# A change to a kernel

A Trainium2 kernel in raw Bass for eight cores. Each change is traced through the code before it is run; then its result is given, and at the end why.

## The inputs

From the reference program:

~~~python
D_MODEL = 1024
BATCH = 8
SEQ = 2048
DEPTH = 1
CHUNK = 64
HEAD_DIM = 64
D_FF = 2816
EPS = 1e-6
NEG_INF = -1e30
H_A = 8
KV_A = 2
G_A = H_A // KV_A
WINDOW_A = 128
BACK_A = WINDOW_A // CHUNK
H_B = 8
BACK_B = 8
REL_CLIP = 128
N_REL = 2 * REL_CLIP + 1
QA = H_A * HEAD_DIM
KVA = KV_A * HEAD_DIM
QB = H_B * HEAD_DIM
D_IN = QA + 2 * KVA + 3 * QB
SPLITS = (QA, QA + KVA, QA + 2 * KVA, QA + 2 * KVA + QB, QA + 2 * KVA + 2 * QB)
D_MIX = QA + QB
N_MOD = 9
kernel_name = "hybrid_chunk_causal_swa_sink_relbias_macaron"
def setup_inputs(seed: int = 0) -> dict:
    key = jax.random.key(seed)
    ks = jax.random.split(key, 32)
    f32 = jnp.float32
    def w(k, shape, fan_in, mult=1.0):
        return jax.random.normal(k, shape, f32) * (mult * fan_in ** -0.5)
    def gain(k, n):
        return 1.0 + 0.05 * jax.random.normal(k, (DEPTH, n), f32)
    def bias(k, n):
        return 0.02 * jax.random.normal(k, (DEPTH, n), f32)
    return {
        "x": jax.random.normal(ks[0], (BATCH, SEQ, D_MODEL), f32),
        "c": jax.random.normal(ks[1], (BATCH, D_MODEL), f32),
        "w_ada": w(ks[2], (DEPTH, D_MODEL, N_MOD * D_MODEL), D_MODEL, 0.3),
        "b_ada": bias(ks[3], N_MOD * D_MODEL),
        "g_pre_ffn1": gain(ks[4], D_MODEL),
        "w_gate1": w(ks[5], (DEPTH, D_MODEL, D_FF), D_MODEL),
        "w_up1": w(ks[6], (DEPTH, D_MODEL, D_FF), D_MODEL),
        "w_down1": w(ks[7], (DEPTH, D_FF, D_MODEL), D_FF),
        "g_post_ffn1": gain(ks[8], D_MODEL),
        "g_pre_mix": gain(ks[9], D_MODEL),
        "w_in": w(ks[10], (DEPTH, D_MODEL, D_IN), D_MODEL),
        "b_in": bias(ks[11], D_IN),
        "sinks_a": jax.random.normal(ks[12], (DEPTH, H_A), f32),
        "rel_bias_b": 0.5 * jax.random.normal(ks[13], (DEPTH, H_B, N_REL), f32),
        "g_grp_a": gain(ks[14], QA),
        "g_grp_b": gain(ks[15], QB),
        "w_out": w(ks[16], (DEPTH, D_MIX, D_MODEL), D_MIX),
        "b_out": bias(ks[17], D_MODEL),
        "g_post_mix": gain(ks[18], D_MODEL),
        "g_pre_ffn2": gain(ks[19], D_MODEL),
        "w_gate2": w(ks[20], (DEPTH, D_MODEL, D_FF), D_MODEL),
        "w_up2": w(ks[21], (DEPTH, D_MODEL, D_FF), D_MODEL),
        "w_down2": w(ks[22], (DEPTH, D_FF, D_MODEL), D_FF),
        "g_post_ffn2": gain(ks[23], D_MODEL),
    }
~~~

## The kernel

This version passes the check below. Parts that the changes do not touch are left out, as marked.

~~~python
import numpy as np
import concourse.bass as bass
import concourse.mybir as mybir
from contextlib import ExitStack
from concourse.bass_utils import run_bass_kernel_spmd
F32 = mybir.dt.float32
BF16 = mybir.dt.bfloat16
AF = mybir.ActivationFunctionType
ALU = mybir.AluOpType
D = 1024
SEQ = 2048
DFF = 2816
NJ = DFF // 128
TPH = 8
NFIRST = 7
EPS = 1e-6
class Tally:
    def __init__(self):
        self.now = {}
        self.value = {}
    def up(self, name, key, by):
        self.now[name] = self.now.get(name, 0) + by
        self.value[(name,) + key] = self.now[name]
class Dry:
    def then_inc(self, *a):
        return self
    def emit(self, *a, **k):
        return self
# ... lines 29 to 31 left out
    def __init__(self, engine, sems):
        self.engine = engine
        self.sems = sems
        self.seen = {}
    def wait_ge(self, name, value):
        if self.engine is not None and self.seen.get(name, 0) < value:
            self.seen[name] = value
            self.engine.wait_ge(self.sems[name], value)
def _win_perm():
    QA0, KA0, VA0, QB0, KB0, VB0 = 0, 512, 640, 768, 1280, 1792
    idx = []
    for g in range(4):
        for kv in range(2):
            h = kv * 4 + g
            idx += list(range(QA0 + h * 64, QA0 + (h + 1) * 64))
    idx += list(range(QB0, QB0 + 512)) + list(range(KB0, KB0 + 512)) + list(range(VB0, VB0 + 512))
    idx += list(range(KA0, KA0 + 128)) + list(range(VA0, VA0 + 128))
    return np.array(idx, dtype=np.int64)
HORDER = [0, 2, 4, 6, 1, 3, 5, 7]
# ... lines 51 to 66 left out
def build_nc(stage=3, dbg=False):
    nc = bass.Bass("TRN2", target_bir_lowering=False)
    def din(name, shape, dt=F32):
        return nc.dram_tensor(name, list(shape), dt, kind="ExternalInput")
# ... lines 71 to 90 left out
    out_d = nc.dram_tensor("out", [SEQ, D], F32, kind="ExternalOutput").ap()
    ggd = nc.dram_tensor("gg_rows", [3, 8, 128], F32, kind="Internal").ap()
    es = ExitStack()
    def sb(name, shape, dt):
        return es.enter_context(nc.sbuf_tensor(name, list(shape), dt))
    X = sb("X", [128, TPH, D], F32)
    HT = sb("HT", [128, 8, 1024], BF16)
    R1 = sb("R1", [128, 11264], F32)
    R2 = sb("R2", [128, 11264], F32)
    RING = sb("RING", [128, 3, 8, 512], BF16)
    KAP = sb("KAP", [128, 512], BF16)
    KBP = sb("KBP", [128, 4, 512], BF16)
    VAP = sb("VAP", [128, 4, 130], BF16)
    VBP = sb("VBP", [128, 4, 520], BF16)
    GG = sb("GG", [128, 1024], F32)
    EA = sb("EA", [128, 2, 8, 128], BF16)
    EB = sb("EB", [128, 2, 8, 128], BF16)
    FAR = sb("FAR", [128, 16], F32)
    XH = sb("XH", [128, 2, 1024], F32)
    SG = sb("SG", [128, 2, 512], F32)
    COLA = sb("COLA", [128, 80], F32)
    COLB = sb("COLB", [128, 69], F32)
    MODT = COLA[:, 0:72]
    ADOT = sb("ADOT", [128, 72], F32)
    GMOD = sb("GMOD", [128, 3, 8], F32)
    IDENT = sb("IDENT", [128, 128], F32)
    IDENTB = sb("IDENTB", [128, 128], BF16)
    YB = sb("YB", [128, 1024], BF16)
    GC = sb("GC", [128, 8], F32)
    SC = sb("SC", [128, 8], BF16)
    NHALF = sb("NHALF", [128, 2], F32)
    EXPS = sb("EXPS", [128, 16], F32)
    EPSC = sb("EPSC", [128, 1], F32)
    SINK = sb("SINK", [128, 8], F32)
    ST = sb("ST", [128, 128], F32)
    BHL = sb("BHL", [128, 1664], BF16)
    ONES = sb("ONES", [128, 128], BF16)
    PSALL = es.enter_context(nc.psum_tensor("psall", [128, 8, 512], F32))
    PS = [PSALL[:, i, :] for i in range(8)]
    PSB = PSALL[:].bitcast(BF16)
    GT = YB[0:8, 0:256].bitcast(F32)
    SCB = KBP[:, 0:2, :].rearrange("p a b -> p (a b)")
    SCW = KBP[:, 2:4, :].rearrange("p a (b m) -> p (a b) m", m=128)
    JNK = SG[:].bitcast(BF16)[:, 0, :]
    HTB = HT[:].rearrange("p k t -> p (k t)")
    HTF = HTB.bitcast(F32)
    VECA = HTF[0:80, 3072:3200]
    VECB = HTF[0:69, 3200:3328]
    BROW0 = HTF[0:1, 0:1664]
    BLO0 = HTB[0:1, 4096:4096 + 1664]
    XHB = XH[:].bitcast(BF16)
    R1b = R1[:].bitcast(BF16)
    R2b = R2[:].bitcast(BF16)
    RINGF = RING[:].bitcast(F32).rearrange("p s k c -> p s (k c)")
    SG1B = SG[:].bitcast(BF16)[:, 1, :]
    XBUF = [XHB[:, 0, 0:1024], XHB[:, 1, 0:1024], YB[:], SG1B]
    WOUT = R1b[:, 14336:22528].rearrange("p (i k c) -> p i k c", i=2, c=512)
    ADAB = [R1b[:, a:a + 4096].rearrange("p (k c) -> p k c", c=512) for a in (3072, 11264, 7168, 18432)]
    AT = R1b.rearrange("p (b j t) -> p b j t", b=2, t=512)
    WD = R2b.rearrange("p (j t) -> p j t", t=1024)
    QAT = R2b[:, 0:4096].rearrange("p (g t) -> p g t", t=1024)
    QBT = R2b[:, 4096:8192].rearrange("p (g t) -> p g t", t=1024)
    KBT = R2b[:, 8192:12288].rearrange("p (g t) -> p g t", t=1024)
    KAT = R2b[:, 12288:13312]
    VA = R2b[:, 13312:14352].rearrange("p (t e) -> p t e", e=130)
    VB = R2b[:, 14352:18512].rearrange("p (t e) -> p t e", e=520)
    PT = [R1b[:, 11264 + i * 1024:12288 + i * 1024] for i in range(3)]
    PT += [R2b[:, 18512 + i * 1024:19536 + i * 1024] for i in range(3)]
    NPT = 5
    C_PSQ, C_PR, C_FSQ, C_FR, C_ON, C_OR, C_DEN, C_SQRT = 0, 16, 24, 32, 40, 56, 72, 104
# ... lines 161 to 163 left out
    def done(name, *key):
        tallies[live[0]].up(name, key, 1)
        return sems.get(name), 1
    def landed(name, *key):
        tallies[live[0]].up(name, key, 16)
        return sems.get(name), 16
    def at(name, *key):
        return name, tallies[0].value[(name,) + key] if live[0] else 0
    def gu_order(n):
        o = [(g, jj, 0) for g in range(n) for jj in range(2)] + [(g, jj, 1) for g in range(n) for jj in range(2)]
        return o + [(g, jj, tb) for g in range(n, 11) for jj in range(2) for tb in range(2)]
# ... lines 175 to 177 left out
    ORDER = [[gu_order(7), rest], [gu_order(2), rest]]
    def made(hf, f, j, tb):
        g, jj = divmod(j, 2)
        if f == 1 and tb == 0 and g < NFIRST + 3:
            return "part_u", hf, g, jj
        if f == 1 and tb == 1 and g < NFIRST:
            g += 11
        return "mul", hf, f, ORDER[hf][f].index((g, jj, tb))
# ... lines 186 to 188 left out
    def add(item, slot=None):
        if slot is None:
            slot = cycle[0]
            cycle[0] = (slot + 1) % 3
        ring.append(item)
        slot_of[item] = slot
        before_in_slot[item] = holder.get(slot)
        holder[slot] = item
    for hf in range(2):
# ... lines 198 to 215 left out
    def rbuf(slot):
        if slot < 3:
            return RING[:, slot, :, :]
        if slot >= 8:
            return ADAB[slot - 6]
        return R2b[:, (slot - 3) * 4096:(slot - 2) * 4096].rearrange("p (k c) -> p k c", c=512)
    def in_ring(item):
        return "ring%d" % slot_of[item], item
    def by_dma(hf, s, t):
        return hf == 1 and s < 2 and t < TPH - 1
    def xbuf_of(s, t):
        return t % 2 if s else 2 + t % 2
    def turned(hf, s, t):
        return ("flip%d" % xbuf_of(s, t) if by_dma(hf, s, t) else "turned"), hf, s, t
    def evac(hf, i, g, tb):
        n = {0: 1, 1: 5, 2: 9, 4: 0}[i] + g + 13 * tb
        return ("evac_a" if n % 2 == 0 else "evac_d"), hf, i, g, tb
    TRIO = ((0, QAT, 48, "qa"), (1, QBT, 52, "qb"), (2, KBT, 56, "kb"))
    LATE_PARTS = 14
    def weighted(kind, ko):
        return kind == "A" or ko >= -1
    class Plan:
        def __init__(self, hf):
            self.pairs, self.first = [], []
            for m in range(TPH):
                M = hf * TPH + m
                self.first.append(len(self.pairs))
                self.pairs += [(m, "A", ko) for ko in (-1, 0) if M + ko >= 0]
                self.pairs += [(m, "B", ko) for ko in (-4, -3, -2, -1, 0) if M + ko >= 0]
            self.n = len(self.pairs)
            self.first.append(self.n)
            self.place, self.tenant, turn, holder = [], [], 0, {}
            for s, (m, kind, ko) in enumerate(self.pairs):
                i = NPT if ko == -4 else turn % NPT
                turn += ko != -4
                self.place.append(i)
                self.tenant.append(holder.get(i))
                holder[i] = s
            self.todo = {e: [] for e in ("pe", "act", "dve", "pool", "dma")}
            self.info = {}
            self.hf = hf
            self.describe(hf)
            self.order = {e: [] for e in self.todo}
            self.bank = {}
            self.run()
        def step(self, engine, name, length, after, rank=3, banks=0, frees=None):
            self.info[name] = (engine, length, [a for a in after if a is not None], rank, banks, frees)
            self.todo[engine].append(name)
        def describe(self, hf):
            step, first, n = self.step, self.first, self.n
            fills = [("proj", i, g, 1) for i in range(3) for g in range(4)] + [("proj", 4, 0, 1)]
            fills += [("va", 4, 5), ("va", 6, 7)] + [("vb", t) for t in range(4, TPH)]
            parts = [("part", g, jj, p) for g in range(NFIRST + 3) for jj in range(2) for p in range(2)]
            self.fills, self.parts = fills, parts
            item_of = {}
            for f in fills:
                item_of[f] = (("win", f[1], 0) if f[1] < 3 else ("win", 4, 1)) if f[0] == "proj" else ("win", 4 if f[0] == "va" else 3, 1)
            for f in parts:
                item_of[f] = ("gu", f[1])
            items = [("win", i, 0) for i in range(3)] + [("win", 4, 1), ("win", 3, 1)] + [("gu", g) for g in range(NFIRST + 3)]
# ... lines 276 to 298 left out
            for f in parts:
                mods = [(w, m) for w in ("mod_a", "mod_d") for m in range(4)]
                step("pe", f, 1.73, [("landed", item_of[f])] + mods, 3, 1)
                g, jj, p = f[1:]
                if p == 0:
                    step("act", ("tanh", g, jj), 0.61, [f, prev], 1)
                    step("dve", ("part_g", g, jj), 0.7, [("tanh", g, jj)], 1, 0, f)
                else:
                    step("dve", ("part_u", g, jj), 0.7, [f, ("part_g", g, jj)], 1, 0, f)
                    prev = ("part_u", g, jj)
            for s, (m, kind, ko) in enumerate(self.pairs):
                need = []
                if m >= 4:
                    need += [("evac", 0 if kind == "A" else 1, g, 1) for g in range(4)]
                if m + ko >= 4:
                    need += [("evac", 4, 0, 1)] if kind == "A" else [("evac", 2, g, 1) for g in range(4)]
                step("pe", ("score", s), 0.44, need, 2, 2)
                old = self.tenant[s]
                step("act", ("exp", s), 1.25 if ko == -4 else 1.06, [("score", s), None if old is None else ("pv", old)], 0, 0, ("score", s))
                need = [("exp", s)]
                if weighted(kind, ko):
                    step("dve", ("weigh", s), 0.71, [("exp", s)], 0)
                    need = [("weigh", s)]
                if m + ko >= 4:
                    need.append(("evac", "va", (m + ko) // 2 * 2, (m + ko) // 2 * 2 + 1) if kind == "A" else ("evac", "vb", m + ko))
                if s == first[m] and m:
                    need.append(("fin", m - 1))
                step("pe", ("pv", s), 0.29, need, 1)
            for m in range(TPH):
                step("dve", ("fin", m), 2.6, [("pv", first[m + 1] - 1), ("back", m - 2) if m >= 2 else None], 0)
                step("dve", ("onsq", m), 1.5, [("fin", m)], 1)
                step("pool", ("onroot", m), 1.1, [("onsq", m)], 0)
                step("dve", ("scale", m), 1.05, [("onroot", m), ("turn", m - 1) if m else None], 0)
                step("pe", ("turn", m), 0.46, [("scale", m)], 0, 1)
                step("dve", ("oht", m), 1.25, [("turn", m)], 0, 0, ("turn", m))
                for hh in range(2):
                    step("pe", ("out", m, hh), 1.95, [("oht", m)], 0, 1)
                    step("act", ("osq", m, hh), 0.82, [("out", m, hh)], 0)
                    step("dve", ("ogate", m, hh), 0.72, [("osq", m, hh)], 0, 0, ("out", m, hh))
                step("pool", ("oroot", m), 1.4, [("osq", m, 1)], 0)
                step("dve", ("oadd", m), 1.3, [("ogate", m, 1), ("oroot", m)], 0)
                step("act", ("fsq", m), 1.28, [("oadd", m)], 1)
                step("pool", ("froot", m), 1.1, [("fsq", m)], 0)
                step("dve", ("pre", m), 0.78, [("froot", m)], 0)
                step("pe", ("back", m), 0.46, [("pre", m)], 0, 2)
                step("act", ("mod_a", m), 1.85, [("back", m)], 0, 0, ("back", m, "a"))
                step("dve", ("mod_d", m), 1.38, [("back", m)], 0, 0, ("back", m, "d"))
        def run(self):
            info, n = self.info, self.n
            end = {}
            free_at = {e: 0.0 for e in self.todo}
            hop = {"pe": 0.15, "act": 0.12, "dve": 0.12, "pool": 0.12, "dma": 1.5}
            pool = {b: 0.0 for b in range(5)}
            opened = [False]
            done_fills = [0]
            parts_from = [None]
            now = 0.0
            left = sum(len(v) for v in self.todo.values())
            def ready(name):
                t = 0.0
                for a in info[name][2]:
                    if a not in end:
                        return None
                    t = max(t, end[a] + (hop[info[a][0]] if info[a][0] != info[name][0] else 0.0))
                return t
            def choose(kind, banks):
                idle = [b for b in sorted(pool) if pool[b] <= now + 1e-9]
                if kind == "score":
                    pairs = [[b, b + 1] for b in idle if b + 1 in idle]
                    return min(pairs, key=lambda v: (v[0] % 2, max(pool[v[0]], pool[v[1]])), default=None)
                if len(idle) < banks:
                    return None
                idle.sort(key=lambda b: ((b ^ 1) in idle and b < 4, pool[b]))
                return sorted(idle[:banks])
            def next_score():
                return min([v[1] for v in self.todo["pe"] if v[0] == "score"], default=n)
            def worth(engine, name, t):
                rank = info[name][3]
                if engine != "pe":
                    return (rank + t, t)
                s = next_score()
                if name in self.fills:
                    k = self.fills.index(name)
                    behind = k < 13 and k + 1 < 14.0 * (s + 1) / self.first[4]
                    return (1.5 if behind else 3, t)
                if name in self.parts:
                    k = self.parts.index(name)
                    if parts_from[0] is None:
                        parts_from[0] = s
                    share = (s - parts_from[0]) / max(1, n - parts_from[0])
                    behind = s < n and k < (len(self.parts) - LATE_PARTS) * share
                    if s < n and k >= len(self.parts) - LATE_PARTS + 2:
                        return None
                    return (1.5 if behind else 3, t)
                return (rank, t)
            while left:
                issued = False
                for engine in self.todo:
                    if free_at[engine] > now + 1e-9:
                        continue
                    best = None
                    seen = set()
                    for name in self.todo[engine]:
                        kind = "fill" if name in self.fills else name[0]
                        if engine in ("pe", "pool", "dma") and kind in seen and kind in ("score", "pv", "fill", "part", "load", "wd", "landed", "turn", "out", "back"):
                            continue
                        seen.add(kind)
# ... lines 406 to 449 left out
    PLAN = [Plan(0), Plan(1)]
    def kv_from(hf, m, ko):
        mk = m + ko
        if mk >= 0:
            return KAT[:, mk * 128:(mk + 1) * 128], [KBT[:, j, mk * 128:(mk + 1) * 128] for j in range(4)], VA[:, mk, :], VB[:, mk, :]
        pk = 4 + mk
        return KAP[:, pk * 128:(pk + 1) * 128], [KBP[:, j, pk * 128:(pk + 1) * 128] for j in range(4)], VAP[:, pk, :], VBP[:, pk, :]
    def head(kind, a, i):
        return 4 * a + i if kind == "A" else 8 + 2 * i + a
    def wd_free(hf, f, q):
        if f == 1:
            return [("pv", hf, PLAN[hf].n - 1)] + ([("kv%d" % i,) for i in range(4)] if hf == 0 else [])
        if hf == 1:
            return [("down", 0, 1, TPH - 1, 1)]
        return [("up", 0, 0, [i for i, o in enumerate(ORDER[0][0]) if o[0] == 3 + q // 2][-1])] if q < 10 else []
    def pe_program(e, w):
        drained = {}
        def claim(b):
            for ev in drained.pop(b, ()):
                w.wait_ge(*at(*ev))
        def ht_wait(hf, s, ts):
            for t in ts:
                if hf == 0 and s == 0:
                    t = max(t, 3)
                w.wait_ge(*at("mod_a", hf, s, t))
                w.wait_ge(*at("mod_d", hf, s, t))
        def back(hf, s, t, xb, b0, b1):
            w.wait_ge(*at("scaled", hf, s, t))
            claim(b0)
            claim(b1)
            ins = None
            for k in range(8):
                bk, c0 = (b1, (k - 4) * 128) if k >= 4 else (b0, k * 128)
                ins = e.transpose(out=PSB[:, bk, c0:c0 + 128], in_=XBUF[xb][:, k * 128:(k + 1) * 128], identity=IDENTB[:])
            ins.then_inc(*done("turned", hf, s, t))
            drained[b0] = [("mod_d", hf, s, t)]
            drained[b1] = [("mod_a", hf, s, t)]
        def gg_row(s, bank):
            w.wait_ge(*at("gcol", s))
            claim(bank)
            e.transpose(out=PS[bank][0:8, 0:128], in_=GC[:], identity=IDENT[:]).then_inc(*done("ggt", s))
            drained[bank] = [("gt", s)]
        def gu(hf, f, hooks):
            s = 2 * f
            for i, (g, jj, tb) in enumerate(ORDER[hf][f]):
# ... lines 495 to 507 left out
                for k in range(8):
                    ins = e.matmul(PS[bU][:], lhsT=rb[:, k, 256 + jj * 128:256 + (jj + 1) * 128],
                                   rhs=HT[:, k, tb * 512:(tb + 1) * 512], start=(k == 0), stop=(k == 7))
                ins.then_inc(*done("up", hf, f, i))
                drained[bG] = [("silu", hf, f, i)]
                drained[bU] = [("mul", hf, f, i)]
# ... lines 514 to 550 left out
        for t in range(4):
            w.wait_ge(*at("scaled", 0, 0, t))
            ins = None
            for k in range(8):
                ins = e.transpose(out=PSB[:, k // 2, (k % 2) * 512 + t * 128:(k % 2) * 512 + (t + 1) * 128],
                                  in_=XBUF[t][:, k * 128:(k + 1) * 128], identity=IDENTB[:])
            ins.then_inc(*done("turned", 0, 0, t))
        for b in range(4):
            drained[b] = [("mod_d" if b % 2 == 0 else "mod_a", 0, 0, 3)]
# ... lines 560 to 569 left out
        def first_hooks(i):
            if i == 11:
                back(0, 0, 4, 0, 6, 7)
            if i == 12:
                back(0, 0, 5, 1, 6, 7)
                back(0, 0, 6, 2, 6, 7)
            if i == 13:
                back(0, 0, 7, 0, 6, 7)
            if i == 21:
                gg_row(0, 7)
        def second_hooks(i):
            if i == 3:
                back(1, 0, 7, 0, 6, 7)
        def proj(hf, i, g, tb, bank):
            item = ("win", hf, i, tb if i >= 3 else 0)
            w.wait_ge(*at(*in_ring(item)))
            ht_wait(hf, 1, range(tb * 4, tb * 4 + 4))
            claim(bank)
            for k in range(8):
                ins = e.matmul(PS[bank][:], lhsT=rbuf(slot_of[item])[:, k, g * 128:(g + 1) * 128],
                               rhs=HT[:, k, tb * 512:(tb + 1) * 512], start=(k == 0), stop=(k == 7))
            ins.then_inc(*done("proj", hf, i, g, tb))
            drained[bank] = [evac(hf, i, g, tb)]
            spent[item] = ("proj", hf, i, g, tb)
        def proj_v(hf, t, bank):
# ... lines 595 to 600 left out
            for k in range(8):
                e.matmul(PS[bank][:], lhsT=HT[:, k, t * 128:(t + 1) * 128], rhs=rbuf(slot_of[item])[:, k, 0:512],
                         start=(k == 0), stop=False)
            e.matmul(PS[bank][:], lhsT=ONES[:, :], rhs=BHL[:, 0:512], start=False, stop=True).then_inc(*done("projv", hf, t))
            drained[bank] = [("vb", hf, t)]
            spent[item] = ("projv", hf, t)
        def proj_va(hf, t, bank, c0):
# ... lines 608 to 617 left out
            e.matmul(PS[bank][:, c0:c0 + 128], lhsT=ONES[:, :], rhs=BHL[:, 512:640], start=False,
                     stop=True).then_inc(*done("projva", hf, t))
            drained[bank] = [("va", hf, t)]
            spent[item] = ("projva", hf, t)
        def part(hf, g, jj, p, bank):
            item = ("gu", hf, 1, g)
            w.wait_ge(*at(*in_ring(item)))
            ht_wait(hf, 2, range(4))
            claim(bank)
            for k in range(8):
                ins = e.matmul(PS[bank][:], lhsT=rbuf(slot_of[item])[:, k, p * 256 + jj * 128:p * 256 + (jj + 1) * 128],
                               rhs=HT[:, k, 0:512], start=(k == 0), stop=(k == 7))
            ins.then_inc(*done("part", hf, g, jj, p))
            drained[bank] = [("part_g" if p == 0 else "part_u", hf, g, jj)]
            spent[item] = ("part", hf, g, jj, p)
        def turn(hf, m, bank):
            w.wait_ge(*at("oscaled", hf, m))
            claim(bank)
            for k in range(8):
                ins = e.transpose(out=PSB[:, bank, k * 128:(k + 1) * 128], in_=YB[:, k * 128:(k + 1) * 128], identity=IDENTB[:])
            ins.then_inc(*done("oturned", hf, m))
            drained[bank] = [("oht", hf, m)]
        def out_proj(hf, m, hh, bank):
            w.wait_ge(*at("wo%d" % hh, hf))
            w.wait_ge(*at("oht", hf, m))
            claim(bank)
            for k in range(8):
                e.matmul(PS[bank][:], lhsT=HT[:, k, m * 128:(m + 1) * 128], rhs=WOUT[:, hh, k, :], start=(k == 0), stop=False)
            e.matmul(PS[bank][:], lhsT=ONES[:, :], rhs=BHL[:, 640 + hh * 512:640 + (hh + 1) * 512], start=False,
                     stop=True).then_inc(*done("oproj", hf, m, hh))
            drained[bank] = [("ogate", hf, m, hh)]
        def score(hf, s, banks):
            m, kind, ko = PLAN[hf].pairs[s]
            ka, kb, va, vb = kv_from(hf, m, ko)
# ... lines 652 to 674 left out
            else:
                for j in range(4):
                    for r in range(2):
                        rows = slice(r * 64, r * 64 + 64)
                        ins = e.matmul(PS[banks[r]][:, j * 128:(j + 1) * 128], lhsT=kb[j][rows, :], rhs=QBT[rows, j, tl],
                                       start=True, stop=True)
            ins.then_inc(*done("score", hf, s))
            for r in range(2):
                drained[banks[r]] = [("exp", hf, s)]
        def pv(hf, s):
            m, kind, ko = PLAN[hf].pairs[s]
            ka, kb, va, vb = kv_from(hf, m, ko)
# ... lines 687 to 699 left out
            for r in range(2):
                for i in range(4):
# ... lines 702 to 706 left out
                    fresh.discard(bk)
            ins.then_inc(*done("pv", hf, s))
            if s == PLAN[hf].first[m + 1] - 1:
                for b in (5, 6, 7):
# ... lines 711 to 749 left out
        for hf in range(2):
            gu(hf, 0, first_hooks if hf == 0 else second_hooks)
            def before(t):
                if hf == 0 and t == 2:
                    gg_row(1, 7)
            def after(t):
                if t >= 1 and not by_dma(hf, 1, t - 1):
                    back(hf, 1, t - 1, (t - 1) % 2, 4, 5)
# ... lines 758 to 761 left out
    def act_program(e, w):
        junk = []
        def square(src, col, event, n=32.0, width=1024):
            if junk:
                w.wait_ge(*at(*junk.pop()))
            junk.append(event)
            return e.activation(out=JNK[:, 0:width], in_=src, func=AF.Square, scale=1.0 / n, accum_out=ST[:, col:col + 1])
        def shifted(s, k):
            return MODT[:, 3 * s * 8 + k:3 * s * 8 + k + 1], GMOD[:, s, k:k + 1]
        def mod_ready(s):
            w.wait_ge(*at("gmod", s))
            w.wait_ge(*at("modt", 3 * s, 0))
            w.wait_ge(*at("modt", 3 * s, 1))
        def mod(hf, s, t, b1):
            mod_ready(s)
            w.wait_ge(*at(*turned(hf, s, t)))
            for k in range(4, 8):
                sh, gm = shifted(s, k)
                tile = HT[:, k, t * 128:(t + 1) * 128]
                ins = e.activation(out=tile, in_=tile if by_dma(hf, s, t) else PSB[:, b1, (k - 4) * 128:(k - 3) * 128],
                                   func=AF.Identity, bias=sh, scale=gm)
            ins.then_inc(*done("mod_a", hf, s, t))
        def gu(hf, f, hooks):
            for i in range(len(ORDER[hf][f])):
                hooks(i)
                w.wait_ge(*at("gate", hf, f, i))
                if i >= 2:
                    w.wait_ge(*at("mul", hf, f, i - 2))
                elif f == 1:
                    w.wait_ge(*at("part_u", hf, NFIRST + 2, 1))
                if i % 2 == 0 and junk:
                    w.wait_ge(*at(*junk.pop()))
                e.activation(out=SG[:, i % 2, :], in_=PS[(i % 3) * 2][:], func=AF.Silu).then_inc(*done("silu", hf, f, i))
        def down(hf, f, after):
            n = len(ORDER[hf][f])
            w.wait_ge(*at("mul", hf, f, n - 1))
            for t in range(TPH):
                b0 = 0 if t % 2 == 0 else 2
                w.wait_ge(*at("down", hf, f, t, 1))
                if junk:
                    w.wait_ge(*at(*junk.pop()))
                junk.append(("psq", hf, f, t))
                e.activation(out=JNK.rearrange("p (a b) -> p a b", a=2), in_=PSALL[:, b0:b0 + 2, :], func=AF.Square,
                             scale=1.0 / 32, accum_out=ST[:, C_PSQ + t:C_PSQ + t + 1]).then_inc(*done("psq", hf, f, t))
                after(t)
# ... lines 807 to 821 left out
        mod_ready(0)
        w.wait_ge(*at("turned", 0, 0, 3))
        w.wait_ge(*at("c19"))
        for k in (2, 3, 6, 7):
# ... lines 826 to 829 left out
        def front(t, i):
            w.wait_ge(*at("xf%d" % t))
            w.wait_ge(*at("mul", 0, 0, (i - 1) // 2 * 2))
            square(X[:, t, :], C_FSQ + t, ("fsq", 0, 0, t)).then_inc(*done("fsq", 0, 0, t))
# ... lines 834 to 847 left out
        def second_hooks(i):
            if i == 3:
                mod(1, 0, 7, 7)
        def proj_evac(hf, i, g, tb, bank):
            w.wait_ge(*at("proj", hf, i, g, tb))
            dst, col = {0: (QAT, 48), 1: (QBT, 52), 2: (KBT, 56), 4: (KAT, 60)}[i]
            dst = KAT[:, tb * 512:(tb + 1) * 512] if i == 4 else dst[:, g, tb * 512:(tb + 1) * 512]
            e.activation(out=dst, in_=PS[bank][:], func=AF.Identity, bias=COLB[:, col + g:col + g + 1],
                         scale=1.0).then_inc(*done(*evac(hf, i, g, tb)))
        def exponent(hf, s, banks):
            w.wait_ge(*at("score", hf, s))
            old, pt = PLAN[hf].tenant[s], PT[PLAN[hf].place[s]]
            if old is not None:
                w.wait_ge(*at("pv", hf, old))
            src = PSALL[:, banks[0]:banks[1] + 1:banks[1] - banks[0], :]
            if PLAN[hf].pairs[s][2] == -4:
# ... lines 864 to 871 left out
        def tanh(hf, g, jj, bank):
            w.wait_ge(*at("part", hf, g, jj, 0))
            if (g, jj) != (0, 0):
                w.wait_ge(*at("part_u", hf, g - 1 + jj, 1 - jj))
            e.activation(out=SG[:, 1, :], in_=PS[bank][:], func=AF.Tanh, scale=0.5).then_inc(*done("tanh", hf, g, jj))
        def v_evac(hf, t, bank):
            w.wait_ge(*at("projv", hf, t))
            e.copy(out=VB[:, t, :].rearrange("p (h e) -> p h e", e=65)[:, :, 0:64],
                   in_=PS[bank][:].rearrange("p (h d) -> p h d", d=64)).then_inc(*done("vb", hf, t))
# ... lines 881 to 915 left out
        for hf in range(2):
# ... lines 917 to 928 left out
            def after(t):
                if t < TPH - 1:
                    w.wait_ge(*at("added", hf, 0, t))
                    square(X[:, t, :], C_FSQ + t, ("fsq", hf, 1, t)).then_inc(*done("fsq", hf, 1, t))
                if t >= 1:
                    mod(hf, 1, t - 1, 5)
# ... lines 935 to 937 left out
            def after_last(t):
                if hf == 0:
                    item = ("xp", t // 2)
                    w.wait_ge(*at(*in_ring(item)))
                    square(RINGF[:, slot_of[item], (t % 2) * 1024:(t % 2) * 1024 + 1024], C_FSQ + t,
                           ("fsq", 1, 0, t)).then_inc(*done("fsq", 1, 0, t))
                    if t >= 1:
                        mod(1, 0, t - 1, 5)
            down(hf, 1, after_last)
    def dve_program(e, w):
        def mod(hf, s, t, b0):
            w.wait_ge(*at("gmod", s))
            w.wait_ge(*at("modt", 3 * s, 1))
            w.wait_ge(*at(*turned(hf, s, t)))
            for k in range(4):
                tile = HT[:, k, t * 128:(t + 1) * 128]
                ins = e.tensor_scalar(out=tile, in0=tile if by_dma(hf, s, t) else PSB[:, b0, k * 128:(k + 1) * 128],
                                      scalar1=GMOD[:, s, k:k + 1], scalar2=MODT[:, 3 * s * 8 + k:3 * s * 8 + k + 1],
                                      op0=ALU.mult, op1=ALU.add)
            ins.then_inc(*done("mod_d", hf, s, t))
        def scale(hf, s, t, src, xb):
            w.wait_ge(*at("froot", hf, s, t))
            e.tensor_scalar(out=XBUF[xb], in0=src, scalar1=ST[:, C_FR + t:C_FR + t + 1], scalar2=None,
                            op0=ALU.mult).then_inc(*done("scaled", hf, s, t))
        def make_gmod(s):
            w.wait_ge(*at("colb"))
            w.wait_ge(*at("modt", 3 * s + 1, 1))
            e.scalar_tensor_tensor(out=GMOD[:, s, :], in0=MODT[:, (3 * s + 1) * 8:(3 * s + 1) * 8 + 8], scalar=1.0,
                                   in1=COLB[:, 8 * s:8 * s + 8], op0=ALU.add, op1=ALU.mult).then_inc(*done("gmod", s))
        def gg_col(s, wgt):
            gi = 3 * s + 2
            if s:
                w.wait_ge(*at("ggt", s - 1))
            w.wait_ge(*at("modt", gi, 1))
            e.scalar_tensor_tensor(out=GC[:], in0=MODT[:, gi * 8:gi * 8 + 8], scalar=wgt, in1=COLB[:, 24 + 8 * s:32 + 8 * s],
                                   op0=ALU.mult, op1=ALU.mult).then_inc(*done("gcol", s))
        def gt(s, bank):
            w.wait_ge(*at("ggt", s))
            if s:
                w.wait_ge(*at("ggd%d" % (s - 1)))
            else:
                w.wait_ge(*at("turned", 0, 0, 6))
            e.tensor_copy(out=GT, in_=PS[bank][0:8, 0:128]).then_inc(*done("gt", s))
        def dots(i, hh, half):
# ... lines 982 to 995 left out
        def gu(hf, f, hooks):
            for i, (g, jj, tb) in enumerate(ORDER[hf][f]):
                hooks(i)
                w.wait_ge(*at("silu", hf, f, i))
                w.wait_ge(*at("up", hf, f, i))
                e.tensor_tensor(out=AT[:, tb, g % 11 * 2 + jj, :], in0=SG[:, i % 2, :], in1=PS[(i % 3) * 2 + 1][:],
                                op=ALU.mult).then_inc(*done("mul", hf, f, i))
        def down(hf, f, before, after):
            for t in range(TPH):
# ... lines 1005 to 1008 left out
                if f == 0 and t >= 2:
                    w.wait_ge(*at(*turned(hf, 1, t - 2)))
                if f == 0 and t < 2 and hf == 0:
                    w.wait_ge(*at("turned", 0, 0, 5 + 2 * (1 - t)))
                if f == 1 and t < 2:
                    w.wait_ge(*at("turned", hf, 2, 6 + t))
                if f == 0 and t == 0 and hf == 1:
                    w.wait_ge(*at("turned", 1, 0, 7))
                e.tensor_tensor(out=XH[:, t % 2, :].rearrange("p (a b) -> p a b", a=2), in0=PSALL[:, b0:b0 + 2, :],
                                in1=GG[:].rearrange("p (a b) -> p a b", a=2), op=ALU.mult).then_inc(*done("gated", hf, f, t))
# ... lines 1019 to 1035 left out
        for t in range(4):
# ... lines 1037 to 1039 left out
            e.tensor_scalar(out=XBUF[t], in0=X[:, t, :], scalar1=ST[:, C_FR + t:C_FR + t + 1], scalar2=None,
                            op0=ALU.mult).then_inc(*done("scaled", 0, 0, t))
        e.memset(ONES[:], 0.0).then_inc(*done("ones0"))
        w.wait_ge(*at("ones0"))
# ... lines 1044 to 1058 left out
        w.wait_ge(*at("modt", 0, 1))
        w.wait_ge(*at("turned", 0, 0, 3))
        w.wait_ge(*at("c19"))
        for k in (0, 1, 4, 5):
# ... lines 1063 to 1067 left out
        def front(t, xb, free):
            if free is not None:
                w.wait_ge(*at("turned", 0, 0, free))
            scale(0, 0, t, X[:, t, :], xb)
        def first_hooks(i):
# ... lines 1073 to 1094 left out
        def second_hooks(i):
            if i == 3:
                mod(1, 0, 7, 6)
        def proj_evac(hf, i, g, tb, bank):
            w.wait_ge(*at("proj", hf, i, g, tb))
            dst, col = {0: (QAT, 48), 1: (QBT, 52), 2: (KBT, 56), 4: (KAT, 60)}[i]
            dst = KAT[:, tb * 512:(tb + 1) * 512] if i == 4 else dst[:, g, tb * 512:(tb + 1) * 512]
            e.tensor_scalar(out=dst, in0=PS[bank][:], scalar1=COLB[:, col + g:col + g + 1], scalar2=None,
                            op0=ALU.add).then_inc(*done(*evac(hf, i, g, tb)))
        def va_evac(hf, t, bank, c0, wait_t):
            w.wait_ge(*at("projva", hf, wait_t))
            e.tensor_copy(out=VA[:, t, :].rearrange("p (h e) -> p h e", e=65)[:, :, 0:64],
                          in_=PS[bank][:, c0:c0 + 128].rearrange("p (h d) -> p h d", d=64)).then_inc(*done("va", hf, t))
# ... lines 1108 to 1120 left out
        def part_g(hf, g, jj, bank):
            w.wait_ge(*at("tanh", hf, g, jj))
            e.scalar_tensor_tensor(out=SG[:, 1, :], in0=SG[:, 1, :], scalar=1.0, in1=PS[bank][:], op0=ALU.add,
                                   op1=ALU.mult).then_inc(*done("part_g", hf, g, jj))
        def part_u(hf, g, jj, bank):
            w.wait_ge(*at("part", hf, g, jj, 1))
            w.wait_ge(*at("part_g", hf, g, jj))
            e.scalar_tensor_tensor(out=AT[:, 0, g * 2 + jj, :], in0=SG[:, 1, :], scalar=0.5, in1=PS[bank][:], op0=ALU.mult,
                                   op1=ALU.mult).then_inc(*done("part_u", hf, g, jj))
        def finalize(hf, m):
            c = C_DEN + (m % 2) * 16
            w.wait_ge(*at("pv", hf, PLAN[hf].first[m + 1] - 1))
            w.wait_ge(*at("exps"))
            w.wait_ge(*at(*(("turned", hf, 2, m - 2) if m >= 2 else turned(hf, 1, 6 + m))))
            for bk, i0, nh in ((5, 0, 7), (6, 7, 7), (7, 14, 2)):
                ov = PS[bk][:, 0:nh * 65].rearrange("p (h e) -> p h e", e=65)
# ... lines 1137 to 1148 left out
        def mixer(hf):
            mix = PLAN[hf]
            if hf == 0:
                w.wait_ge(*at("table"))
                e.memset(EB[64:128, 0, :, 0:64], 0.0).then_inc(*done("tabclear"))
            w.wait_ge(*at("down", hf, 0, TPH - 1, 1))
            e.memset(PT[NPT][0:64, :].rearrange("p (h q) -> p h q", q=128)[:, :, 64:128], 0.0).then_inc(*done("unseen", hf))
            for t in range(4):
# ... lines 1157 to 1229 left out
        for hf in range(2):
            gu(hf, 0, first_hooks if hf == 0 else second_hooks)
            def before(t):
                if hf != 0:
                    return
                for n, half in {0: ((0, 0), (0, 1), (1, 0)), 7: ()}.get(t, ((t + 1, 0),)):
                    dots(5 + n // 2, n % 2, half)
                if t == 2:
                    gt(1, 7)
                if t == 6:
                    make_gmod(2)
            def after(t):
                if hf == 0 and t < 7:
                    dots(5 + (t + 1) // 2, (t + 1) % 2, 1)
                    if t == 0:
                        gg_col(1, 1.0)
                    if t == 6:
                        gg_col(2, 0.5)
                if t < TPH - 1:
                    scale(hf, 1, t, X[:, t, :], t % 2)
                if t >= 1:
                    mod(hf, 1, t - 1, 4)
# ... lines 1252 to 1254 left out
            def after_last(t):
                if hf == 0:
                    item = ("xp", t // 2)
                    w.wait_ge(*at(*in_ring(item)))
                    xb = 2 + t % 2 if t < 7 else 0
                    if t in (2, 3, 4, 5, 6):
                        w.wait_ge(*at(*turned(1, 0, t - 2)))
                    scale(1, 0, t, RINGF[:, slot_of[item], (t % 2) * 1024:(t % 2) * 1024 + 1024], xb)
                    if t % 2 == 1:
                        spent[item] = ("scaled", 1, 0, t)
                    if t >= 1:
                        mod(1, 0, t - 1, 4)
            down(hf, 1, lambda t: None, after_last)
    def pool_program(e, w):
# ... lines 1269 to 1293 left out
        def wd_piece(hf, f, q):
            for ev in wd_free(hf, f, q):
                w.wait_ge(*at(*ev))
            e.dma_start(out=WD[:, 2 * q:2 * q + 2, :], in_=wd_d[f][q]).then_inc(*landed("wd%d" % q, hf, f))
        def root(c, c3, n, key):
            e.tensor_scalar(out=ST[:, c3:c3 + n], in0=ST[:, c:c + n], scalar1=EPS, scalar2=None,
                            op0=ALU.add).then_inc(*done("rooteps", *key))
            w.wait_ge(*at("nhalf"))
            w.wait_ge(*at("rooteps", *key))
            e.tensor_tensor(out=ST[:, c3:c3 + n], in0=ST[:, c3:c3 + n], in1=NHALF[:, 0:n], op=ALU.pow).then_inc(*done(*key))
        def froot(hf, s, t):
            w.wait_ge(*at("fsq", hf, s, t))
            root(C_FSQ + t, C_FR + t, 1, ("froot", hf, s, t))
        def proot(hf, f, t):
            w.wait_ge(*at("psq", hf, f, t))
            root(C_PSQ + t, C_PR + t, 1, ("proot", hf, f, t))
# ... lines 1310 to 1335 left out
        def mixer(hf):
            mix = PLAN[hf]
            w.wait_ge(*at("down", hf, 0, TPH - 1, 1))
            e.memset(VA.rearrange("p t (h e) -> p t h e", e=65)[:, :, :, 64:65], 1.0)
            e.memset(VB.rearrange("p t (h e) -> p t h e", e=65)[:, :, :, 64:65], 1.0).then_inc(*done("vones", hf))
# ... lines 1341 to 1364 left out
        def gu(hf, f, extra):
            order = ORDER[hf][f]
            for i, (g, jj, tb) in enumerate(order):
                if all(o[0] != g for o in order[i + 1:]):
                    if nxt[0] < len(ring):
                        load()
                    for q in extra.get(g, ()):
                        wd_piece(hf, f, q)
        for hf in range(2):
# ... lines 1374 to 1385 left out
            gu(hf, 1, {NFIRST + 7: range(7, 11)})
            for t in range(TPH):
                proot(hf, 1, t)
                if hf == 0:
                    froot(1, 0, t)
                    if t % 2 == 1:
                        load()
    def sp_program(e, w):
        def gg_store(s):
            w.wait_ge(*at("gt", s))
            e.dma_start(out=ggd[s], in_=GT).then_inc(*landed("ggd%d" % s))
        def gg_load(hf, s):
            w.wait_ge(*at("ggd%d" % s))
            e.dma_start(out=GG[:], in_=ggd[s].rearrange("a b -> (a b)").partition_broadcast(128)).then_inc(*landed("gg", hf, s))
        def flip(s, t, read):
            w.wait_ge(*at(*read))
            w.wait_ge(*at("scaled", 1, s, t))
            e.dma_start_transpose(out=HT[:, :, t * 128:(t + 1) * 128],
                                  in_=XBUF[xbuf_of(s, t)]).then_inc(*landed(*turned(1, s, t)))
        e.dma_start(out=IDENT[:], in_=ident_d).then_inc(*landed("c0"))
        e.dma_start(out=VECA[0:72, :], in_=bada_d).then_inc(*landed("c1"))
        e.dma_start(out=VECA[72:80, :], in_=c_d).then_inc(*landed("c2"))
        e.dma_start(out=VECB[0:24, :], in_=gpre_d).then_inc(*landed("c3"))
        e.dma_start(out=VECB[24:48, :], in_=gpost_d).then_inc(*landed("c4"))
        e.dma_start(out=VECB[48:61, :], in_=bqk_d).then_inc(*landed("c5"))
        e.dma_start(out=VECB[61:69, :], in_=ggrp_d).then_inc(*landed("c6"))
        e.dma_start(out=BROW0, in_=brow_d).then_inc(*landed("c7"))
        e.dma_start(out=SINK[:], in_=sinks_d.partition_broadcast(128)).then_inc(*landed("c8"))
        e.dma_start(out=FAR[:, 0:8], in_=rbfar_d.partition_broadcast(128)).then_inc(*landed("c9"))
        w.wait_ge(*at("blo0"))
        e.dma_start(out=BHL[1:2, :], in_=BLO0).then_inc(*landed("c19"))
        gg_store(0)
        gg_load(0, 0)
        gg_store(1)
        for hf in range(2):
            if hf == 1:
                for t in range(TPH - 1):
                    flip(1, t, ("up", 1, 0, len(ORDER[1][0]) - 1))
            w.wait_ge(*at("gated", hf, 0, TPH - 1))
            gg_load(hf, 1)
            if hf == 0:
                gg_store(2)
                w.wait_ge(*at(*evac(0, 4, 0, 1)))
                e.dma_start(out=KAP[:], in_=KAT[:, 512:1024]).then_inc(*landed("kv0"))
                for j in range(4):
                    w.wait_ge(*at(*evac(0, 2, j, 1)))
                w.wait_ge(*at("dot", 8, 1, 3))
# ... lines 1433 to 1436 left out
                w.wait_ge(*at("vb", 0, 7))
                e.dma_start(out=VBP[:], in_=VB[:, 4:8, :]).then_inc(*landed("kv3"))
            w.wait_ge(*at("ogate", hf, TPH - 1, 1))
            gg_load(hf, 2)
            for t in range(TPH):
                r = (hf * TPH + t) * 128
                w.wait_ge(*at("added", hf, 1, t))
                e.dma_start(out=out_d[r:r + 128, :], in_=X[:, t, :]).then_inc(*landed("o%d" % t, hf))
                if hf == 0 and t < TPH - 1:
                    flip(0, t, ("up", 0, 1, len(ORDER[0][1]) - 1))
                if hf == 0:
                    w.wait_ge(*at("o%d" % t, hf))
                    e.dma_start(out=X[:, t, :], in_=x_d[(TPH + t) * 128:(TPH + t + 1) * 128, :]).then_inc(*landed("xl%d" % t))
            if hf == 0:
                w.wait_ge(*at("gated", 0, 1, TPH - 1))
                gg_load(1, 0)
        for t in range(TPH):
            w.wait_ge(*at("o%d" % t, 1))
    for program in (pe_program, act_program, dve_program, pool_program, sp_program):
        program(Dry(), Waits(None, None))
    for name in tallies[0].now:
        sems[name] = es.enter_context(nc.semaphore("s_" + name))
# ... lines 1459 to 1461 left out
        def _(e):
            pe_program(e, Waits(e, sems))
        @block.scalar
        def _(e):
            act_program(e, Waits(e, sems))
        @block.vector
        def _(e):
            dve_program(e, Waits(e, sems))
        @block.gpsimd
        def _(e):
            pool_program(e, Waits(e, sems))
        @block.sync
        def _(e):
            sp_program(e, Waits(e, sems))
# ... lines 1476 to 1479 left out
_NC_CACHE = {}
# ... lines 1481 to 1499 left out
    def cols(w, n):
        return np.ascontiguousarray(w.reshape(8, 128, w.shape[1] // n, n).transpose(2, 1, 0, 3))
    def gu(a, b):
        return np.ascontiguousarray(np.concatenate([cols(f(inp[a])[0], 256), cols(f(inp[b])[0], 256)], axis=3))
    def down(a):
        return np.ascontiguousarray(f(inp[a])[0].reshape(11, 2, 128, 1024).transpose(0, 2, 1, 3))
# ... lines 1506 to 1527 left out
def kernel(stage=3, **inputs):
    in_maps = _prep_inputs(inputs)
    if stage not in _NC_CACHE:
        _NC_CACHE[stage] = build_nc(stage)
    nc = _NC_CACHE[stage]
    res = run_bass_kernel_spmd(nc, in_maps, core_ids=list(range(8)))
    out = np.stack([np.asarray(r["out"], dtype=np.float32) for r in res.results], axis=0)
    return out
~~~

## The check

Each version is built for the chip and then run in the instruction-level simulator with its race detector on. The run must end, and the outputs must be finite and agree with the reference within bounds. A version can fail by a data race, a semaphore race, a deadlock, NaN or inf, wrong values, a read of memory that it has not written, or a refusal by the build. The simulator fills memory that was never written with NaN and refuses most reads of bytes that still belong to an earlier tile.

## Change 1, to the kernel above

~~~diff
--- before.py
+++ after.py
@@ -222,7 +222,7 @@
     def in_ring(item):
         return "ring%d" % slot_of[item], item
     def by_dma(hf, s, t):
-        return hf == 1 and s < 2 and t < TPH - 1
+        return (hf, s) != (0, 0) and s < 2 and t < TPH - 1
     def xbuf_of(s, t):
         return t % 2 if s else 2 + t % 2
     def turned(hf, s, t):
@@ -231,7 +231,7 @@
         n = {0: 1, 1: 5, 2: 9, 4: 0}[i] + g + 13 * tb
         return ("evac_a" if n % 2 == 0 else "evac_d"), hf, i, g, tb
     TRIO = ((0, QAT, 48, "qa"), (1, QBT, 52, "qb"), (2, KBT, 56, "kb"))
-    LATE_PARTS = 14
+    PACE = [(14, True, 3, 14, 0.5), (8, False, 3, 14, 0.0)]
     def weighted(kind, ko):
         return kind == "A" or ko >= -1
     class Plan:
@@ -254,6 +254,7 @@
             self.todo = {e: [] for e in ("pe", "act", "dve", "pool", "dma")}
             self.info = {}
             self.hf = hf
+            self.early, self.held, self.values, self.late, self.weight = PACE[hf]
             self.describe(hf)
             self.order = {e: [] for e in self.todo}
             self.bank = {}
@@ -312,7 +313,7 @@
                     need += [("evac", 0 if kind == "A" else 1, g, 1) for g in range(4)]
                 if m + ko >= 4:
                     need += [("evac", 4, 0, 1)] if kind == "A" else [("evac", 2, g, 1) for g in range(4)]
-                step("pe", ("score", s), 0.44, need, 2, 2)
+                step("pe", ("score", s), 0.34 if kind == "A" else 0.42, need, 2, 2)
                 old = self.tenant[s]
                 step("act", ("exp", s), 1.25 if ko == -4 else 1.06, [("score", s), None if old is None else ("pv", old)], 0, 0, ("score", s))
                 need = [("exp", s)]
@@ -323,7 +324,7 @@
                     need.append(("evac", "va", (m + ko) // 2 * 2, (m + ko) // 2 * 2 + 1) if kind == "A" else ("evac", "vb", m + ko))
                 if s == first[m] and m:
                     need.append(("fin", m - 1))
-                step("pe", ("pv", s), 0.29, need, 1)
+                step("pe", ("pv", s), 0.25, need, 1)
             for m in range(TPH):
                 step("dve", ("fin", m), 2.6, [("pv", first[m + 1] - 1), ("back", m - 2) if m >= 2 else None], 0)
                 step("dve", ("onsq", m), 1.5, [("fin", m)], 1)
@@ -347,7 +348,7 @@
             info, n = self.info, self.n
             end = {}
             free_at = {e: 0.0 for e in self.todo}
-            hop = {"pe": 0.15, "act": 0.12, "dve": 0.12, "pool": 0.12, "dma": 1.5}
+            hop = {"pe": 0.28, "act": 0.12, "dve": 0.12, "pool": 0.12, "dma": 1.5}
             pool = {b: 0.0 for b in range(5)}
             opened = [False]
             done_fills = [0]
@@ -375,19 +376,21 @@
             def worth(engine, name, t):
                 rank = info[name][3]
                 if engine != "pe":
-                    return (rank + t, t)
+                    return (rank * self.weight + t, t)
                 s = next_score()
                 if name in self.fills:
                     k = self.fills.index(name)
-                    behind = k < 13 and k + 1 < 14.0 * (s + 1) / self.first[4]
-                    return (1.5 if behind else 3, t)
+                    if s < self.first[4]:
+                        due = k < self.early * (s + 1) / self.first[4]
+                        return (1.5, t) if due else None if self.held else (3, t)
+                    return (1.5 if k < 13 else self.values, t)
                 if name in self.parts:
                     k = self.parts.index(name)
                     if parts_from[0] is None:
                         parts_from[0] = s
                     share = (s - parts_from[0]) / max(1, n - parts_from[0])
-                    behind = s < n and k < (len(self.parts) - LATE_PARTS) * share
-                    if s < n and k >= len(self.parts) - LATE_PARTS + 2:
+                    behind = s < n and k < (len(self.parts) - self.late) * share
+                    if s < n and k >= len(self.parts) - self.late + 2:
                         return None
                     return (1.5 if behind else 3, t)
                 return (rank, t)
@@ -1397,11 +1400,11 @@
         def gg_load(hf, s):
             w.wait_ge(*at("ggd%d" % s))
             e.dma_start(out=GG[:], in_=ggd[s].rearrange("a b -> (a b)").partition_broadcast(128)).then_inc(*landed("gg", hf, s))
-        def flip(s, t, read):
+        def flip(hf, s, t, read):
             w.wait_ge(*at(*read))
-            w.wait_ge(*at("scaled", 1, s, t))
+            w.wait_ge(*at("scaled", hf, s, t))
             e.dma_start_transpose(out=HT[:, :, t * 128:(t + 1) * 128],
-                                  in_=XBUF[xbuf_of(s, t)]).then_inc(*landed(*turned(1, s, t)))
+                                  in_=XBUF[xbuf_of(s, t)]).then_inc(*landed(*turned(hf, s, t)))
         e.dma_start(out=IDENT[:], in_=ident_d).then_inc(*landed("c0"))
         e.dma_start(out=VECA[0:72, :], in_=bada_d).then_inc(*landed("c1"))
         e.dma_start(out=VECA[72:80, :], in_=c_d).then_inc(*landed("c2"))
@@ -1418,9 +1421,8 @@
         gg_load(0, 0)
         gg_store(1)
         for hf in range(2):
-            if hf == 1:
-                for t in range(TPH - 1):
-                    flip(1, t, ("up", 1, 0, len(ORDER[1][0]) - 1))
+            for t in range(TPH - 1):
+                flip(hf, 1, t, ("up", hf, 0, len(ORDER[hf][0]) - 1))
             w.wait_ge(*at("gated", hf, 0, TPH - 1))
             gg_load(hf, 1)
             if hf == 0:
@@ -1443,7 +1445,7 @@
                 w.wait_ge(*at("added", hf, 1, t))
                 e.dma_start(out=out_d[r:r + 128, :], in_=X[:, t, :]).then_inc(*landed("o%d" % t, hf))
                 if hf == 0 and t < TPH - 1:
-                    flip(0, t, ("up", 0, 1, len(ORDER[0][1]) - 1))
+                    flip(1, 0, t, ("up", 0, 1, len(ORDER[0][1]) - 1))
                 if hf == 0:
                     w.wait_ge(*at("o%d" % t, hf))
                     e.dma_start(out=X[:, t, :], in_=x_d[(TPH + t) * 128:(TPH + t + 1) * 128, :]).then_inc(*landed("xl%d" % t))
~~~

### Trace

1. The hunks in diff order.
 - `by_dma` becomes true for (hf 0, s 1, t 0..6). This touches `turned`, both `mod` functions, PE `after`, the semaphores `flip0`/`flip1`, and buffers HT and XBUF[0..1].
 - `LATE_PARTS` becomes `PACE`, with five values per half, and `Plan.__init__` unpacks them.
 - The modelled lengths of score and pv and the PE hop change. Only plan order and banks can move.
 - `worth` gets a rank weight, a hold on fills, and new late and values parameters.
 - `flip` takes hf.
 - The SP loop now issues seven flips for hf 0 as well, after `gg_store(1)` and before `gated`.
 - The call `flip(0, t, ...)` becomes `flip(1, 0, t, ...)`.

2. `by_dma`. For hf 0: s 0 gives False; s 1 gives True for t 0..6 and False for t 7. For hf 1 nothing changes: s 0 and s 1 are True for t 0..6. In hf 0, s 1, `turned` names `flip%d` with `xbuf_of(1,t)=t%2`. PE `after` skips `back(0,1,t-1,...)` for t 1..7, and tile 7 stays on PE.

3. `PACE`. `PACE[0]=(14, True, 3, 14, 0.5)` unpacks to early, held, values, late, weight before `describe` and `run`. Could a held fill stall the planner? While s < first[4] a fill with k >= 14*(s+1)/first[4] returns None. The scores of m < 4 need no fill, since `if m >= 4` and `if m + ko >= 4` guard those needs, so s keeps moving. From first[4] on, fills rank 1.5 or 3. Parts already returned None in the passing code, so `run` accepts None. Much of `run` is left out. No stall follows from the printed lines.

4. Weights 0.5 and 0.0 and the new lengths. They reorder work among steps whose dependences are declared. The emitted functions wait by event: `tanh` waits `part_u` of the preceding part, and `part_u` waits `part_g`. Bank reuse on PE goes through `claim`, which waits on the recorded drain events. The values in `tallies` follow the emitted order. Nothing printed breaks.

5. HT under the new DMA. Does flip(0,1,t) overwrite HT while `gu(0,0)` reads it? The flip waits `("up", 0, 0, len(ORDER[0][0]) - 1)`, the last matmul group of that phase, and the Trainium skill states that matmuls complete in program order. That closes it. The readers of HT afterwards use `ht_wait`, which covers `mod_a` and `mod_d`. Those mods work in place, on k 4..7 in ScalarE and k 0..3 in VectorE, each after the full flip count.

6. XBUF[0..1] overlap XH. `gated(t)` for t >= 2 waits `turned(hf, 1, t - 2)`, now the flip semaphore, so the DMA has finished reading XH[t%2]. `finalize` for m 0 waits `turned(0,1,6)`, which is flip0, and m 1 waits the PE tile 7. Closed.

7. Semaphore sharing. flip0 in hf 0 serves t 0, 2, 4, 6 at 16, 32, 48, 64. The Trainium skill warns that two DMAs in flight on one semaphore can fill each other's count. Here flip t=2 needs `scaled(0,1,2)`, which follows `gated(2)` on VectorE, and that waited for t=0's full 16. Only one is in flight per semaphore. Hf 1, s 0 uses flip2/flip3 by `2 + t % 2`. Transposes all come from SP, so they are one stream.

8. The position in SP's queue. The new order is:
 - `gg_store(0)`, `gg_load(0, 0)`, `gg_store(1)`
 - then for hf 0: `flip(0,1,0)` ... `flip(0,1,6)`
 - then the wait on `gated(0,0,7)`.
 `gg_store(1)` begins with `w.wait_ge(*at("gt", s))`, that is, gt of s = 1. SP executes its waits in order, so no hf-0 flip is issued before gt(1). In the old code the next SP step was only `gated(0,0,7)`, late in the same phase, so waiting there cost nothing.

9. Who makes gt(1)? VectorE does, in its hf-0 `before(t)`: `if t == 2: gt(1, 7)`. It needs ggt(1), from PE's `before` at t = 2 (`gg_row(1, 7)`), and gcol(1), from VectorE's `after` at t = 0 (`gg_col(1, 1.0)`). Question: does VectorE wait on an hf-0 flip before it reaches `before(2)`?

10. By hand, VectorE's first down phase.
 - t=0: dots, gated(0), added(0); `after(0)` has dots, gg_col(1) and scale(0,1,0). No mod.
 - t=1: before(1) does dots; gated(1); `after(1)` has dots, `scale(hf, 1, 1, ...)`, then `if t >= 1: mod(hf, 1, t - 1, 4)`, which is mod(0,1,0).
 - That mod executes `w.wait_ge(*at(*turned(hf, s, t)))`, now flip0 >= 16.
 - t=2: before(2) would issue gt(1).
 flip0 reaches 16 only by flip(0,1,0), which sits on SP behind the wait for gt(1). gt(1) sits on VectorE behind the wait for flip0. Previously mod(0,1,0) waited on PE's `back(0,1,0)`, which has no SP predecessor.

11. Can the left-out part of VectorE's `down` (its two ends) undo this? It would have to call `after(1)` later than `before(2)`, as in a loop skewed by one tile. ScalarE's printed `down` ends iteration t with `after(t)`. The VectorE hooks put half of a dot in `before` and the other half at the start of `after(t)`, just ahead of `scale`, which waits for `froot` of the tile just added. That filler suits an unskewed loop. The guard `turned(hf, 1, t - 2)` in `gated` would be redundant in an unskewed loop. But `after_last` holds an equally redundant wait on `turned(1, 0, t - 2)` after mod(1,0,t-2), so it does not show a skew. With a skewed loop, gt(1) would precede the flip0 wait and the cycle would vanish; that stays as the doubt.

12. The other engines do not break the cycle. ScalarE in `after(1)` does mod(0,1,0), also on flip0, and stops there. PE can finish its matmuls until bank reuse needs the drain events, but it cannot supply flip0 or gt(1). Pool cannot either.

13. The later SP order is consistent. flip 6 needs scaled(0,1,6) and precedes `gated(0,0,7)`, and mod(0,1,6) comes in after(7). `flip(1, 0, t, ...)` yields the same names as the old call.

14. Weighing: memory and semaphore counts for the new transposes close by steps 5 to 7. The ordering on SP closes a loop: SP waits gt(1), VectorE waits flip0 before gt(1), and flip0 is behind SP's wait. It is met on every schedule, in the first down phase at tile 1, before any output is written, provided `down` runs `after(1)` before `before(2)`. The forecast is a deadlock.

Verdict before the run: it deadlocks (chance of passing: 23 in 100).

### Result

The version deadlocked.

~~~text
DeadlockException: Deadlock detected!
simulate(): machine quiescent with 5 timeline(s) still parked — deadlock:
  Core 0: SP waits for DVE, DVE waits for SP.
  Core 0: SP is stuck at I-12305 (EventSemaphore, just before kernel.py:1399): s_gt (Sem151) is 1 and must be >= 2. DVE I-9950 (TensorCopy, kernel.py:983) would add 1, but comes 12 instructions after I-9940, where DVE is stuck; 1 more instruction would add to it.
  Core 0: DVE is stuck at I-9940 (EventSemaphore, just before kernel.py:957): s_flip0 (Sem227) is 0 and must be >= 16. SP I-12309 (DmaTransposeAnt, kernel.py:1406) would add 16, but comes 4 instructions after I-12305, where SP is stuck; 7 more instructions would add to it.
  Core 0: PE is stuck at I-1282 (EventSemaphore, just before kernel.py:530): s_gated (Sem152) is 2 and must be >= 3. DVE I-9952 (TensorTensor, kernel.py:1020) would add 1, but comes 14 instructions after I-9940, where DVE is stuck; 29 more instructions would add to it.
  Core 0: ACT is stuck at I-8363 (EventSemaphore, just before kernel.py:784): s_flip0 (Sem227) is 0 and must be >= 16. SP I-12309 (DmaTransposeAnt, kernel.py:1406) would add 16, but comes 4 instructions after I-12305, where SP is stuck; 7 more instructions would add to it.
  Core 0: PL is stuck at I-11639 (EventSemaphore, just before kernel.py:1302): s_psq (Sem125) is 2 and must be >= 3. ACT I-8370 (Activation, kernel.py:807) would add 1, but comes 7 instructions after I-8363, where ACT is stuck; 29 more instructions would add to it.
~~~

## Trying a fix

Step 10 found it: `s_flip0` at 0 of 16 holds VectorE in `mod(0,1,0)`, 12 instructions before the `gt(1)` that SP's `gg_store(1)` needs (`s_gt` 1 of 2). The store must follow `flip(0,1,0)`; placing it after `flip(0,1,1)` also fits, since `scaled(0,1,1)` precedes that `mod`.

~~~diff
--- before.py
+++ after.py
@@ -1420,8 +1420,9 @@
         gg_store(0)
         gg_load(0, 0)
-        gg_store(1)
         for hf in range(2):
             for t in range(TPH - 1):
                 flip(hf, 1, t, ("up", hf, 0, len(ORDER[hf][0]) - 1))
+                if hf == 0 and t == 1:
+                    gg_store(1)
             w.wait_ge(*at("gated", hf, 0, TPH - 1))
             gg_load(hf, 1)
~~~

Flips 0 and 1 now need only the finished matmuls and scales that VectorE issues before its first flip wait. It then reaches `gt(1)`, the store runs, and flip 2 follows. `ggd1` still lands before `gg_load(0, 1)`, and `GT` shares no bytes with `XBUF[0]` or `XBUF[1]`. The remaining risk is a hidden fault in the replanned mixer, whose `run` and emission are partly left out; passing is likelier than not. Chance of passing: 80 in 100.

The patched version passed the check.

The pass confirms that moving `gg_store(1)` cures the cycle, and that the rest of the change holds in the simulator; the patched version was not run on a chip. No hunk or flip is given up, and flip 2 already needs `scaled(0,1,2)`, which follows `gt(1)` on VectorE. The store would also fit after all seven flips. One phrase needs correcting: "need only" omits `gg_store(0)` and `gg_load(0, 0)`, still ahead on SP.

## Why change 1 failed

SP and VectorE each run their waits in program order; the printed code gives that order for SP, and the message confirms it and shows VectorE's. Before the change the hf-0 transposes of s 1 came from PE's `back`, and SP's next step was only the wait on `gated`. A chip would hang as well (not run): the waits are real instructions, and the Trainium skill names an unsatisfiable set of semaphore waits as a cause of hangs.

The trace in hindsight. The forecast was right, and steps 8 to 10 decided it. Step 10 has one false phrase: `back(0,1,0)` "has no SP predecessor". It waits on `scaled`, which follows `gated` on VectorE; that reads `GG`, which SP's `gg_load(0, 0)` fills. That load stands ahead of `gg_store(1)`, so the cycle is unaffected.

Step 11 rested partly on the left-out part of VectorE's `down`. The result settles its doubt: VectorE stops ahead of gt(1), so `after(1)` runs before `before(2)`. Step 12 is confirmed for ScalarE, stuck on flip0, and for PE, stuck on `gated`. Step 3 rested on the left-out part of `run`. The first run reached simulation, so the planner did not stall, and the patched version ran to its end with the new plan and transposes.

To carry over. When work moves onto an engine's in-order queue, list the waits already ahead of it there, and check whether any event they need is produced only after a consumer of the moved work has waited for it.
